# A change to a kernel

A Trainium2 kernel in Tile. Each change is traced through the code before it is run; then its result is given, and at the end why.

## The inputs

From the reference program:

~~~python
D_MODEL = 1024
BATCH = 1
SEQ = 256
DEPTH = 2
N_A = DEPTH // 2
N_B = DEPTH - N_A
H_A = 16
NOPE_A = 64
ROPE_A = 32
V_A = 64
Q_LORA = 768
KV_LORA = 256
WIDTH_A = H_A * V_A
QBLOCK = 128
H_B = 16
HD_B = 64
WIDTH_B = H_B * HD_B
MOBA_BLOCK = 256
MOBA_TOPK = 3
QCHUNK = 8
THETA = 10000.0
LN_EPS = 1e-5
RMS_EPS = 1e-6
ALPHA = (2 * DEPTH) ** 0.25
BETA = (8 * DEPTH) ** (-0.25)
DEPTH_2 = 1
EPS = 1e-6
GRID_W = 64
D_MIX = D_MODEL
GLA_HEADS = 4
GLA_DK = 64
GLA_DV = 128
GLA_KEY_WIDTH = GLA_HEADS * GLA_DK
GLA_WIDTH = GLA_HEADS * GLA_DV
GLA_GATE_RANK = 16
GLA_GATE_NORM = 16.0
GLA_CHUNK = 64
ATT_HEADS = 8
ATT_KV_HEADS = 2
ATT_HEAD_DIM = 64
ATT_WIDTH = ATT_HEADS * ATT_HEAD_DIM
ATT_KV_WIDTH = ATT_KV_HEADS * ATT_HEAD_DIM
Q_BLOCK = 128
ROPE_THETA = 10000.0
N_GROUPS = 8
EXPERTS_PER_GROUP = 8
N_EXPERTS = N_GROUPS * EXPERTS_PER_GROUP
TOP_K = 2
D_EXPERT = 512
MOE_BLOCK = 128
D_IN = 2336
_drawn_inputs = setup_inputs
def setup_inputs(seed=0):
    out = dict(first_inputs(seed))
    for name, value in second_inputs(seed + 1).items():
        if name != "x":
            out[name + "_2"] = value
    return out
def setup_inputs(seed=0):
    import zlib
    import numpy as np
    out = dict(_drawn_inputs(seed))
    spreads = {}
    factors = {'mla_q_norm': 8.0,
     'mla_kv_norm': 8.0,
     'gla_up_fwd_bias_2': 3.324,
     'gla_up_bwd_bias_2': 2.951,
     'gla_out_gain_2': 6.815,
     'q_norm_gain_2': 3.028,
     'k_norm_gain_2': 4.171,
     'att_out_gain_2': 3.177,
     'norm2_gain_2': 2.891,
     'b_group_2': 6.954,
     'b_expert_2': 8.0,
     'final_gain_2': 2.834}
    for name, (base, spread) in spreads.items():
        noise = np.random.default_rng([zlib.crc32(name.encode()), seed]).standard_normal(out[name].shape)
        drawn = base * np.exp(spread * noise) if base else spread * noise
        out[name] = __import__('jax').numpy.asarray(drawn.astype(out[name].dtype))
    for name, factor in factors.items():
        out[name] = (out[name] * factor).astype(out[name].dtype)
    return out
~~~

## The kernel

This version passes the check below. Parts that the changes do not touch are left out, as marked.

~~~python
import math
from contextlib import ExitStack
import numpy as np
import concourse.bass as bass
import concourse.tile as tile
from concourse import mybir
from concourse.bass import ds
F32 = mybir.dt.float32
F32R = mybir.dt.float32r
BF = mybir.dt.bfloat16
I32 = mybir.dt.int32
AF = mybir.ActivationFunctionType
OP = mybir.AluOpType
AX = mybir.AxisListType
PSUM = bass.MemoryType.PSUM
SP = mybir.EngineType.SP
T = 256
D = 1024
ALPHA = 4.0 ** 0.25
LN_EPS = 1e-5
EPS = 1e-6
NEG = -1.0e30
N_EXPERTS = 64
CAP = 32
MAX_EXTRA = 16
RING = 8
RING_ORDER = (3, 5, 2, 4, 7, 1, 0, 6)
NPAIR = RING // 2
NDOWN = 3
NSPLIT = 4
LAST_DOWN = ((0, 3072), (3072, 4096))
def _layout(entries):
    off, table = 0, {}
    for name, n in entries:
        table[name] = (off, n)
        off += n
    return table, off
CA, CA_N = _layout([("mask", 128), ("cosA", 64), ("sinA", 64), ("cosB", 128), ("sinB", 128)])
CC, CC_N = _layout([("M1f", 128), ("M1b", 128), ("M3f", 128), ("M3b", 128), ("M4f", 128), ("M4b", 128),
                    ("chunk", 2), ("mf", 128), ("mb", 128), ("C1", 128), ("C2", 128)])
CM, CM_N = _layout([("strict", 128), ("iota32", 32), ("w64", 64), ("w8", 8), ("u64", 64), ("eid", 64)])
def _consts():
    f = np.float32
    t = np.arange(T, dtype=f)
    def tok(a):
        return a.reshape(2, 128, -1).transpose(1, 0, 2).reshape(128, -1)
    def rope(dim):
        inv = f(10000.0) ** (-np.arange(0, dim, 2, dtype=f) / f(dim))
        ang = t[:, None] * inv[None, :]
        c, s = np.cos(ang), np.sin(ang)
        return tok(np.concatenate([c, c], 1)), tok(np.concatenate([-s, s], 1))
    p = np.arange(128)
    a = np.zeros((128, CA_N), f)
    def put(dst, table, name, v):
        o, n = table[name]
        dst[:, o:o + n] = v
# ... lines 57 to 77 left out
    col = np.tile(np.arange(64), 4).astype(f)
# ... lines 79 to 93 left out
def block_kernel(tc, x, xt, w_in_a, w_ga_a, w_uq, w_ukv, w_o_a, w_moba, w_o_b, ln, cols, w_in_c, w_zk, up_aug,
# ... lines 95 to 97 left out
    V, S, G, PE = nc.vector, nc.scalar, nc.gpsimd, nc.tensor
    dma = nc.sync.dma_start
    ctx = ExitStack()
    def pool(name, bufs, **kw):
        return tc.tile_pool(name=name, bufs=bufs, reuse_waits="tile", **kw)
# ... lines 103 to 105 left out
    def cst(t, table, name, a=0, b=None):
        o, n = table[name]
        return t[:, o + a:o + (n if b is None else b)]
    idle, owner, wanted = list(range(RING)), {}, []
    def raw_slot(dtype=F32):
        i = idle.pop(0 if not wanted else idle.index(wanted.pop(0)))
        s = ring[i].tile([128, 4096], dtype, name="w")
        owner[id(s)] = (i, s)
        return s
    def give(*views):
        for v in views:
            idle.append(owner.pop(id(v))[0])
    def arena_of(s):
        off = [0]
        def take(n, parts=128):
            o = off[0]
            off[0] += n
            assert off[0] <= s.shape[-1]
            return s[:parts, o:o + n]
        owner[id(take)] = (owner.pop(id(s))[0], take) if id(s) in owner else None
        return take
    def arena(dtype=F32):
        return arena_of(raw_slot(dtype))
    rot = {}
    def set_rot(name, views):
        rot[name] = [list(views), 0]
    def turn_of(name):
        r = rot[name]
        r[1] += 1
        return r[0][(r[1] - 1) % len(r[0])]
    def slot(kt, n):
        s = raw_slot()
        v = s[:, :kt * n].rearrange("p (k n) -> p k n", k=kt)
        owner[id(v)] = (owner.pop(id(s))[0], v)
        return v
    def row_bcast(ap, n, off=0):
        return bass.AP(tensor=ap.tensor, offset=ap.offset + off, ap=[[0, 128], [1, n]])
    def dump(name, ap):
        if dbg is not None and name in dbg:
            dma(dbg[name], ap)
# ... lines 146 to 149 left out
    ident = keep.tile([128, 128], F32, name="ident")
    cols_t = keep.tile([128, 40], F32, name="cols_t")
    ones_b = keep.tile([128, 128], BF, name="ones_b")
    res = keep.tile([128, 2, D], F32, name="res")
    cm = keep.tile([128, CM_N], F32, name="cm")
    strict_b = keep.tile([128, 128], BF, name="strict_b")
    io = keep.tile([128, 32], F32, name="io")
    ca = keep.tile([128, CA_N], F32, name="ca")
    ident_b = fk.tile([128, 128], BF, name="ident_b")
    mask_b = fk.tile([128, 128], BF, name="mask_b")
    ones_f = fk.tile([128, 1], F32, name="ones_f")
    V.memset(ones_f, 1.0)
    G.memset(ones_b, 1.0)
    def route_consts():
        dma(cm, cst_m)
        G.tensor_copy(strict_b, cst(cm, CM, "strict"))
        G.tensor_scalar(io, cst(cm, CM, "iota32"), -1000.0, None, op0=OP.add)
    gq_col, gkv_col, g1_col = cols_t[:, 0:6], cols_t[:, 6:8], cols_t[:, 8:16]
    gmix_col, g2_col, g2n_col = cols_t[:, 16:24], cols_t[:, 24:32], cols_t[:, 32:40]
    def rsqrt(pool, dst, src, n):
        t = pool.tile([128, 24], F32, name="rs_t")[:, :n]
        V.tensor_scalar(dst.bitcast(I32), src.bitcast(I32), -0.5, float(0x5F1FFFF9), op0=OP.mult, op1=OP.add)
        c = 0.375 * 0.703952253
        V.tensor_tensor(t, dst, dst, OP.mult)
        V.scalar_tensor_tensor(t, t, -c, src, op0=OP.mult, op1=OP.mult)
        V.scalar_tensor_tensor(dst, t, c * 2.38924456, dst, op0=OP.add, op1=OP.mult)
        V.tensor_tensor(t, dst, dst, OP.mult)
        V.scalar_tensor_tensor(t, t, 64.0 / 9.0, src, op0=OP.mult, op1=OP.mult)
        V.scalar_tensor_tensor(t, t, -10.0 / 3.0, t, op0=OP.add, op1=OP.mult)
        V.scalar_tensor_tensor(dst, t, 5.0, dst, op0=OP.add, op1=OP.mult)
    small = front.enter_context(pool("small", 5))
    ps = front.enter_context(pool("ps", 2, space=PSUM))
    def split_w(w, kt, nn, lo_on=(V,), room=None):
        per = min(kt, max(1, 1024 // nn))
        parts = []
        for k0 in range(0, kt, per):
            n = min(per, kt - k0)
            hi, lo = ((wsp.tile([128, 1024], F32R, name=nm)[:, :n * nn] if room is None else room[i](n * nn))
                      .rearrange("p (k n) -> p k n", k=n) for i, nm in enumerate(("wh", "wl")))
            S.activation(hi, w[:, k0:k0 + n, :], AF.Copy)
            lo_on[len(parts) // per % len(lo_on)].tensor_tensor(lo, w[:, k0:k0 + n, :], hi.bitcast(F32), OP.subtract)
            parts += [(hi[:, i, :], lo[:, i, :]) for i in range(n)]
        return parts
    def new_acc(n, tag="acc"):
        return ps.tile([128, 512], F32, name=tag)[:, :n]
    def mm3(acc, xt, t, parts, k0=0, k1=None):
        xh, xl = xt
        last = len(parts) - 1
        for k in range(k0, last + 1 if k1 is None else k1):
            wh, wl = parts[k]
            a = xh[:, k, t * 128:(t + 1) * 128]
            b = xl[:, k, t * 128:(t + 1) * 128]
            PE.matmul(acc, a, wh, start=k == 0, stop=False)
            PE.matmul(acc, a, wl, start=False, stop=False)
            PE.matmul(acc, b, wh, start=False, stop=k == last)
    def new_xt():
        return (xtp.tile([128, 8, T], F32R, name="xth"), xtp.tile([128, 8, T], F32R, name="xtl"))
    def arena_xt():
        a = arena(F32R)
        return tuple(a(2048).rearrange("p (k t) -> p k t", k=8) for _ in range(2)), a
    def flip_split(src, xt, k0, nk, t, scale=1.0, colscale=None, tag="tp"):
        hi, lo = xt
        sl = slice(t * 128, (t + 1) * 128)
        for j0 in range(0, nk, 4):
            n = min(4, nk - j0)
            pt = ps.tile([128, 512], F32, name=tag).rearrange("p (a b) -> p a b", a=4)
            for j in range(n):
                PE.transpose(pt[:, j, :], src[:, (j0 + j) * 128:(j0 + j + 1) * 128], ident)
            if colscale is None:
                h = hi[:, k0 + j0:k0 + j0 + n, sl]
# ... lines 220 to 232 left out
    def silu2(dst, acc, half=0.5):
        n = acc.shape[-1]
        th = turn_of("th")[:, :n]
        S.activation(th, acc, AF.Tanh, scale=half)
        V.scalar_tensor_tensor(dst, th, 1.0, acc, op0=OP.add, op1=OP.mult)
    flip_n = [0]
    def evac(dst, src):
        flip_n[0] += 1
        if flip_n[0] % 2:
            S.activation(dst, src, AF.Copy)
        else:
            V.tensor_copy(dst, src)
    def attend(n, groups, sums, causal):
        scs = []
        for items, _ in groups:
            m = len(items)
            sc = ps.tile([128, 512], F32, name="sc")[:, :m * n].rearrange("p (m n) -> p m n", m=m)
            if causal:
                PE.matmul(sc[:, :, n - 128:], ident_b, mask_b[:, None, :].to_broadcast([128, m, 128]), start=True, stop=False,
                          skip_group_check=True)
            scs.append(sc)
# ... lines 254 to 259 left out
    def weigh(n, sc, items, scale, sums):
        m = len(items)
        mx = small.tile([128, 4], F32, name="mx")[:, :m]
        nb = small.tile([128, 4], F32, name="nb")[:, :m]
# ... lines 264 to 274 left out
        pt = ps.tile([128, 4, 128], F32, name="tp")
        for j in range(m):
            for c in range(kt):
                PE.transpose(pt[:, j * kt + c, :], p[:, j, c * 128:(c + 1) * 128], ident)
        pT = turn_of("pT").rearrange("p (a b) -> p a b", a=4)
        evac(pT[:, :m * kt, :], pt[:, :m * kt, :])
# ... lines 281 to 283 left out
    def rope(x3, cos, sin, h, half):
        t1 = turn_of("rp")[:, :h * 2 * half].rearrange("p (h d) -> p h d", h=h)
        t2 = turn_of("rp")[:, :h * 2 * half].rearrange("p (h d) -> p h d", h=h)
        cb = cos[:, None, :].to_broadcast([128, h, 2 * half])
        G.tensor_tensor(t1, x3, cb, OP.mult)
        for a, b in ((0, half), (half, 0)):
            G.tensor_tensor(t2[:, :, a:a + half], x3[:, :, b:b + half],
                            sin[:, None, a:a + half].to_broadcast([128, h, half]), OP.mult)
        G.tensor_tensor(x3, t1, t2, OP.add)
    lnw = [None]
    def load_ln(layer):
        if lnw[0] is not None:
            give(lnw[0])
        s = raw_slot()
        dma(s[:, 0:D], row_bcast(ln, D, layer * D))
        dma(s[:, D:2 * D], row_bcast(ln, D, (2 + layer) * D))
        lnw[0] = s
    ln_st = {}
    def add_resid(acc, t, c, stats):
        z = res[:, t, c * 512:(c + 1) * 512]
        V.scalar_tensor_tensor(z, z, ALPHA, acc, op0=OP.mult, op1=OP.add)
        if c == 0:
            ln_st[t] = small.tile([128, 2, 6], F32, name="bst")
        V.bn_stats(ln_st[t][:, c, :], z)
    def layer_norm(t, after_half):
        mv = small.tile([128, 2], F32, name="mv")
        V.bn_aggr(mv, ln_st[t])
        ve = small.tile([128, 1], F32, name="ve")
        V.tensor_scalar(ve, mv[:, 1:2], 1.0, LN_EPS, op0=OP.mult, op1=OP.add)
        r = small.tile([128, 1], F32, name="lnr")
        rsqrt(small, r, ve, 1)
        for c in range(2):
            sl = slice(c * 512, (c + 1) * 512)
            z = res[:, t, sl]
            V.scalar_tensor_tensor(z, z, mv[:, 0:1], lnw[0][:, sl], op0=OP.subtract, op1=OP.mult)
            V.scalar_tensor_tensor(z, z, r, lnw[0][:, D + c * 512:D + (c + 1) * 512], op0=OP.mult, op1=OP.add)
            after_half(t, c)
    def load_out(w_dram):
        return [load(w_dram, c, 8, 512) for c in range(2)]
    def out_proj(ws, oT, done_chunk, done_tile):
        room = arena(F32R), arena(F32R)
        parts = [split_w(ws[0], 8, 512), split_w(ws[1], 8, 512, room=room)]
        give(*ws)
        for t in range(2):
            for c in range(2):
                acc = new_acc(512)
                mm3(acc, oT, t, parts[c])
                done_chunk(acc, t, c)
            done_tile(t)
        give(*room)
    gate2 = fk.tile([128, 2, D], F32, name="gate2")
    xraw, win = raw_slot(), [slot(8, 512), slot(8, 512)]
    xr = xraw[:, :2048].rearrange("p (k t) -> p k t", k=8)
    for c in (1, 0):
# ... lines 338 to 341 left out
        if c:
            dma(cols_t, cols)
    dma(ident, cst_i)
    dma(ca, cst_a)
    wukv = slot(2, 2048)
# ... lines 347 to 352 left out
    give(xraw)
    G.tensor_copy(ident_b, ident)
    G.tensor_copy(mask_b, cst(ca, CA, "mask"))
    (cqh, cql), cq_room = arena_xt()
# ... lines 357 to 361 left out
    for c in (1, 0):
# ... lines 363 to 365 left out
        for k, (wh, wl) in enumerate(parts):
            for f4 in range(4):
                fs = slice(f4 * 128, (f4 + 1) * 128)
                o = accs[f4 // 2][:, f4 % 2, :]
                PE.matmul(o, wh[:, fs], xT[0][:, k, :], start=k == 0 and f4 % 2 == 0, stop=False, skip_group_check=True)
                PE.matmul(o, wh[:, fs], xT[1][:, k, :], start=False, stop=False, skip_group_check=True)
                PE.matmul(o, wl[:, fs], xT[0][:, k, :], start=False, stop=k == 7 and f4 % 2 == 1, skip_group_check=True)
        for f4 in range(4):
            f = c * 4 + f4
# ... lines 375 to 385 left out
    def load(w_dram, c, kt, n):
        w = slot(kt, n)
        dma(w, w_dram[c].rearrange("p (k n) -> p k n", k=kt))
        return w
    def load_gate(c):
        return load(w_ga_a, c, 8, 352)
    def load_uq(g):
        return load(w_uq, g, 6, 384)
# ... lines 394 to 408 left out
    for t in range(2):
        dma(res[:, t, :], x[t * 128:(t + 1) * 128, :])
    gate_chunk(0, gw[0])
    ssp = ps.tile([128, 512], F32, name="pv")
# ... lines 413 to 415 left out
    ms = small.tile([128, 4], F32, name="ms")
    V.tensor_scalar(ms[:, 0:2], ssp[:, 0:2], 1.0 / 768, EPS, op0=OP.mult, op1=OP.add)
    V.tensor_scalar(ms[:, 2:4], ssp[:, 2:4], 1.0 / 256, EPS, op0=OP.mult, op1=OP.add)
    rA = fk.tile([128, 4], F32, name="rA")
    rsqrt(small, rA, ms, 4)
    sA = fk.tile([128, 2], F32, name="sA")
# ... lines 422 to 425 left out
    def finish_group(g, t, pv, sums):
        rs = small.tile([128, 4], F32, name="rs")
        V.reciprocal(rs, sums)
        gs = gate2[:, t, g * 256:(g + 1) * 256].rearrange("p (h d) -> p h d", h=4)
        G.tensor_tensor(gs, gs, rs[:, :, None].to_broadcast([128, 4, 64]), OP.mult)
        V.tensor_tensor(gs, pv.rearrange("p (h d) -> p h d", h=4), gs, OP.mult)
        flip_split(gate2[:, t, g * 256:(g + 1) * 256], oT, 2 * g, 2, t, scale=0.5)
# ... lines 433 to 441 left out
    for g in range(4):
# ... lines 443 to 473 left out
        for t in range(2):
            for src, dst in ((ktok, kT), (qtok, qT)):
                pt = ps.tile([128, 4, 128], F32, name="tp")
                for h in range(4):
                    PE.transpose(pt[0:96, h, :], src[t][:, h, :], ident)
                evac(dst[0:96, :, t * 128:(t + 1) * 128], pt[0:96])
        for t in range(2):
            n = 128 * (t + 1)
            sums = small.tile([128, 4], F32, name="sums")
            pv = ps.tile([128, 512], F32, name="pv")[:, 0:256]
            def item(h):
                return (qT[0:96, h, t * 128:(t + 1) * 128], kT[0:96, h, 0:n], [vtok[c][:, h, :] for c in range(t + 1)],
                        pv[:, h * 64:(h + 1) * 64], h)
# ... lines 487 to 493 left out
    def load_moba(g):
        return load(w_moba, 2 * g, 8, 512), load(w_moba, 2 * g + 1, 8, 512)
    def to_x1T(t, c):
        if x1T[0] is None:
            x1T[0] = new_xt()
        flip_split(res[:, t, c * 512:(c + 1) * 512], x1T[0], 4 * c, 4, t)
    moba_w = {0: load_moba(0)}
    out_proj(wo, oT, lambda acc, t, c: add_resid(acc, t, c, None), lambda t: layer_norm(t, to_x1T))
    give(oT_room)
    dump("x1", res)
    xB = x1T[0]
    oT, oT_room = arena_xt()
# ... lines 506 to 516 left out
    for g in range(4):
# ... lines 518 to 543 left out
        for t in range(2):
            for src, dst in ((ktok, kT), (qtok, qT)):
                pt = ps.tile([128, 4, 128], F32, name="tp")
                for j in range(2):
                    PE.transpose(pt[:, j, :], src[t][:, 2 * j:2 * j + 2, :], ident)
                evac(dst[:, 0:2, t * 128:(t + 1) * 128], pt[:, 0:2, :])
        for t in range(2):
            n = 128 * (t + 1)
            sums = small.tile([128, 4], F32, name="sums")
            pv = ps.tile([128, 512], F32, name="pv")[:, 0:256]
# ... lines 554 to 568 left out
    def to_uT(t, c):
        if uT[0] is None:
            uT[0] = new_xt()
        flip_split(res[:, t, c * 512:(c + 1) * 512], uT[0], 4 * c, 4, t, colscale=g1_col)
    wzk, wqk = load(w_zk, 0, 8, 288), load(w_in_c, 0, 8, 512)
    out_proj(wo, oT, lambda acc, t, c: add_resid(acc, t, c, None), lambda t: layer_norm(t, to_uT))
    give(oT_room, lnw[0])
    dump("x2", res)
    if dbg is not None and "h" not in dbg and "Y" not in dbg and "full" not in dbg:
        front.close()
# ... lines 579 to 598 left out
    r1 = fk.tile([128, 3, 2], F32, name="r1")
    ss1 = fk.tile([128, 2, 2], F32, name="ss1")
    for t in range(2):
        for c in range(2):
            jk = turn_of("jk")
            S.activation(jk, res[:, t, c * 512:(c + 1) * 512], AF.Square, accum_out=ss1[:, t, c:c + 1])
        ms1 = small.tile([128, 1], F32, name="ms1")
        V.tensor_tensor(ms1, ss1[:, t, 0:1], ss1[:, t, 1:2], OP.add)
# ... lines 607 to 610 left out
    def proj_c(w, done, lo_on=(V,)):
        n = w.shape[-1]
        parts = split_w(w, 8, n, lo_on)
        give(w)
        for t in range(2):
            acc = new_acc(n)
            mm3(acc, uT[0], t, parts)
            done(acc, t, r1[:, 0, t:t + 1])
    gg2 = fk.tile([128, 2, 512], F32, name="gg2")
# ... lines 620 to 630 left out
    ssa = fk.tile([128, 2, 10], F32, name="ssa")
    rqk = fk.tile([128, 2, 10], F32, name="rqk")
    sqa = fk.tile([128, 2, 8], F32, name="sqa")
# ... lines 634 to 645 left out
    def turn(x3, n, u, t):
        t2 = turn_of("tu").rearrange("p (h d) -> p h d", h=8)[:, :n]
        t24 = t2.rearrange("p h (i two) -> p h i two", two=2)
        x4 = x3.rearrange("p h (i two) -> p h i two", two=2)
        w2 = tab[:, u, t, 1, :].rearrange("p (i two) -> p i two", two=2)
        for a, b in ((0, 1), (1, 0)):
            G.tensor_tensor(t24[:, :, :, a], x4[:, :, :, b], w2[:, None, :, a].to_broadcast([128, n, 32]), OP.mult)
        t1 = turn_of("tu").rearrange("p (h d) -> p h d", h=8)[:, :n]
        V.tensor_tensor(t1, x3, tab[:, u, t, None, 0, :].to_broadcast([128, n, 64]), OP.mult)
        V.tensor_tensor(x3, t1, t2, OP.add)
    def heads_ready(x3, n, i0, t, r):
        sqt = turn_of("jk").rearrange("p (h d) -> p h d", h=8)[:, :n]
        S.activation(sqt, x3, AF.Square)
        V.tensor_reduce(ssa[:, t, i0:i0 + n], sqt, axis=AX.X, op=OP.add)
        V.tensor_scalar(ssa[:, t, i0:i0 + n], ssa[:, t, i0:i0 + n], 1.0 / 64, EPS, op0=OP.mult, op1=OP.add)
        rsqrt(small, rqk[:, t, i0:i0 + n], ssa[:, t, i0:i0 + n], n)
    def done_aq(acc, t, r):
        x3 = aq[:, t]
        S.activation(x3, acc.rearrange("p (h d) -> p h d", h=8), AF.Copy, scale=r)
        heads_ready(x3, 8, 0, t, r)
        V.tensor_scalar(sqa[:, t, :], rqk[:, t, 0:8], 0.125, None, op0=OP.mult)
        turn(x3, 8, 0, t)
        pt = ps.tile([128, 4, 128], F32, name="tp")
        for j in range(4):
            PE.transpose(pt[:, j, :], x3[:, 2 * j:2 * j + 2, :], ident)
        evac(qTa[:, :, t * 128:(t + 1) * 128], pt)
    def done_akv(acc, t, r):
# ... lines 673 to 680 left out
        pt = ps.tile([128, 4, 128], F32, name="tp")
        for j in range(2):
            PE.transpose(pt[:, j, :], kd[:, j], ident)
        evac(kTa[:, 0:2, t * 128:(t + 1) * 128], pt[:, 0:2, :])
    def done_zk(acc, t, r):
        S.activation(ztok[:, t, :, 0:16], acc[:, 0:32].rearrange("p (d n) -> p d n", d=2), AF.Copy, scale=r)
        pt = ps.tile([128, 4, 128], F32, name="tp")
        for d in range(2):
            PE.transpose(pt[0:17, d, :], ztok[:, t, d, :], ident)
        V.tensor_copy(zT[:, :, t * 128:(t + 1) * 128], pt[0:17, 0:2, :])
        done_akv(acc[:, 32:288], t, r)
# ... lines 692 to 694 left out
    dp = ps.tile([128, 512], F32, name="pv")[:, 0:16].rearrange("p (h n) -> p h n", h=4)
    for t in range(2):
        zp = ps.tile([128, 512], F32, name="sc")
# ... lines 698 to 713 left out
    for t in range(2):
        for nm in ("M1", "M3", "M4"):
            bp = ps.tile([128, 512], F32, name="sc")
# ... lines 717 to 725 left out
    def done_qk(acc, t, r):
        S.activation(gqk[:, t, 0:256], acc[:, 0:256], AF.Copy, scale=r1[:, 1, t:t + 1])
        V.tensor_scalar(gqk[:, t, 256:512], acc[:, 256:512], r, None, op0=OP.mult)
# ... lines 729 to 737 left out
    for t in range(2):
# ... lines 739 to 746 left out
        pt = ps.tile([128, 4, 128], F32, name="tp")
        for h in range(4):
            PE.transpose(pt[:, h, :], q4[:, h], ident)
        evac(q4T[:, :, t * 128:(t + 1) * 128], pt)
        for r in range(2):
            rr = slice(r * 64, r * 64 + 64)
            kp = ps.tile([128, 512], F32, name="pv" if r else "sc").rearrange("p (h v) -> p h v", h=4)
# ... lines 754 to 769 left out
    sso = fk.tile([128, 2, 4], F32, name="sso")
    ro = fk.tile([128, 2, 4], F32, name="ro")
    for t in range(2):
        eT = {}
        for nm, sg, off in (("qe", 1.0, 0), ("ke", -1.0, 256)):
# ... lines 775 to 777 left out
            pt = ps.tile([128, 4, 128], F32, name="tp")
            for i in range(4):
                PE.transpose(pt[:, i, :], e_[:, i * 128:(i + 1) * 128], ident)
            eT[nm] = a3v[t * 4 + (2 if nm == "qe" else 3)].rearrange("p (a b) -> p a b", a=4)
            evac(eT[nm], pt)
        scm = []
        for p_ in range(2):
            pp = slice(p_ * 64, p_ * 64 + 64)
            sc = ps.tile([128, 512], F32, name="sc").rearrange("p (d j c) -> p d j c", d=2, j=2)
            for d in range(2):
                for j in range(2):
                    PE.matmul(sc[:, d, j, :], eT["ke"][pp, d * 2 + j, :], eT["qe"][pp, d * 2 + j, :], start=True, stop=True)
            m_ = a4t[:, 3072 + p_ * 512:3584 + p_ * 512].rearrange("p (d j c) -> p d j c", d=2, j=2)
            G.memset(m_, 0.0)
            for d in range(2):
                V.copy_predicated(m_[:, d], mi[:, d:d + 1, :].to_broadcast([128, 2, 128]), sc[:, d])
            scm.append(m_)
        op = ps.tile([128, 512], F32, name="pv").rearrange("p (h v) -> p h v", h=4)
        for h in range(4):
            j, p_ = divmod(h, 2)
            for d in range(2):
                PE.matmul(op[:, h, :], scm[p_][:, d, j, :], gv[:, t, h * 128:(h + 1) * 128],
                          start=h == 0 and d == 0, stop=False, skip_group_check=True)
        for h in range(4):
            for r in range(2):
                n = 2 * t + r
                PE.matmul(op[r * 64:r * 64 + 64, h, :], q4T[:, h, n * 64:(n + 1) * 64], st[n][:, h, :],
                          start=False, stop=h == 3, skip_group_check=True)
        for h in range(4):
            jk = turn_of("jk")[:, 0:128]
            S.activation(jk, op[:, h, :], AF.Square, accum_out=sso[:, t, h:h + 1])
        V.tensor_copy(mix[:, t, 0:512].rearrange("p (h v) -> p h v", h=4), op)
        V.tensor_scalar(sso[:, t, :], sso[:, t, :], 1.0 / 128, EPS, op0=OP.mult, op1=OP.add)
        rsqrt(small, ro[:, t, :], sso[:, t, :], 4)
        V.tensor_scalar(ro[:, t, :], ro[:, t, :], r1[:, 2, t:t + 1], None, op0=OP.mult)
    give(a1, a2, a3, a4)
    proj_c(waq, done_aq)
    wanted[:] = [6]
    wo = [load(w_out, 0, 8, 512)]
    ssm = fk.tile([128, 2], F32, name="ssm")
    rm = fk.tile([128, 2], F32, name="rm")
    def gqa(t):
        sums = small.tile([128, 8], F32, name="sums8")
        pv = ps.tile([128, 512], F32, name="pv")
        for kvh in range(2):
            groups = []
            for par in range(2):
                pp = slice(par * 64, par * 64 + 64)
                items = []
                for j in range(2):
                    h = 4 * kvh + 2 * j + par
                    items.append((qTa[pp, h // 2, t * 128:(t + 1) * 128], kTa[pp, kvh, :],
                                  [av[:, c, kvh, :] for c in range(2)], pv[:, h * 64:(h + 1) * 64], h))
                h0 = 4 * kvh + par
                groups.append((items, sqa[:, t, h0:h0 + 3:2]))
            attend(T, groups, sums, False)
        rs = small.tile([128, 8], F32, name="rs8")
        V.reciprocal(rs, sums)
        o_ = mix[:, t, 512:1024]
        V.tensor_tensor(o_.rearrange("p (h d) -> p h d", h=8), pv.rearrange("p (h d) -> p h d", h=8),
                        rs[:, :, None].to_broadcast([128, 8, 64]), OP.mult)
        jk = turn_of("jk")
        S.activation(jk, o_, AF.Square, accum_out=ssm[:, t:t + 1])
        V.tensor_scalar(ssm[:, t:t + 1], ssm[:, t:t + 1], 1.0 / 512, EPS, op0=OP.mult, op1=OP.add)
        rsqrt(small, rm[:, t:t + 1], ssm[:, t:t + 1], 1)
        V.tensor_scalar(o_, o_, rm[:, t:t + 1], None, op0=OP.mult)
    gqa(0)
    gqa(1)
    proj_c(wg, lambda acc, t, r: silu2(gg2[:, t], acc, r1[:, 2, t:t + 1]))
    wanted[:] = [0]
    wo.append(load(w_out, 1, 8, 512))
    mixT = new_xt()
    wo_parts = [split_w(w, 8, 512) for w in wo]
    give(*wo)
    for t in range(2):
        g4 = gg2[:, t].rearrange("p (h v) -> p h v", h=4)
        m4 = mix[:, t, 0:512].rearrange("p (h v) -> p h v", h=4)
        G.tensor_tensor(m4, m4, ro[:, t, :, None].to_broadcast([128, 4, 128]), OP.mult)
        V.tensor_tensor(m4, m4, g4, OP.mult)
        flip_split(mix[:, t, 0:512], mixT, 0, 4, t, colscale=gmix_col, tag="acc")
    dump("mix", mix)
    set_rot("hT", [mix[:, 0, 0:512], mix[:, 1, 0:512]])
    set_rot("jk", [mix[:, 0, 512:1024]])
    ssh = fk.tile([128, 2, 2], F32, name="ssh")
    r2 = keep.tile([128, 2], F32, name="r2")
    L = keep.tile([128, 2, 72], F32, name="L")
    wrt = fk.tile([128, 8, 72], F32, name="wrt")
    dma(wrt, w_rt)
    brt = fk.tile([128, 72], F32, name="brt")
    dma(brt, row_bcast(b_rt, 72))
    lps = {}
    def add_h(acc, t, c):
        hsl = res[:, t, c * 512:(c + 1) * 512]
        V.tensor_tensor(hsl, acc, hsl, OP.add)
        jk = turn_of("jk")
        S.activation(jk, hsl, AF.Square, accum_out=ssh[:, t, c:c + 1])
        pt = ps.tile([128, 4, 128], F32, name="tp")
        for j in range(4):
            PE.transpose(pt[:, j, :], hsl[:, j * 128:(j + 1) * 128], ident)
        hT = turn_of("hT").rearrange("p (a b) -> p a b", a=4)
        V.tensor_tensor(hT, pt, g2n_col[:, 4 * c:4 * c + 4, None].to_broadcast([128, 4, 128]), OP.mult)
        if c == 0:
            lps[t] = ps.tile([128, 512], F32, name="pv")[:, 0:72]
        for j in range(4):
            PE.matmul(lps[t], hT[:, j, :], wrt[:, 4 * c + j, :], start=c == 0 and j == 0, stop=c == 1 and j == 3)
        if c == 1:
            ms = small.tile([128, 1], F32, name="ms1")
            V.tensor_tensor(ms, ssh[:, t, 0:1], ssh[:, t, 1:2], OP.add)
            V.tensor_scalar(ms, ms, 1.0 / D, EPS, op0=OP.mult, op1=OP.add)
            rsqrt(small, r2[:, t:t + 1], ms, 1)
            V.scalar_tensor_tensor(L[:, t, :], lps[t], r2[:, t:t + 1], brt, op0=OP.mult, op1=OP.add)
    for c in range(2):
        accs = [new_acc(512) for _ in range(2)]
        for t in range(2):
            mm3(accs[t], mixT, t, wo_parts[c], 0, 4)
        for t in range(2):
            if c == 0:
                flip_split(mix[:, t, 512:1024], mixT, 4, 4, t, colscale=gmix_col)
            mm3(accs[t], mixT, t, wo_parts[c], 4)
            add_h(accs[t], t, c)
    w8, w64 = cst(cm, CM, "w8"), cst(cm, CM, "w64")
    early = arena_of(keep.tile([128, CA_N], F32, name="ca"))
    def tiny(n, name):
        return early(2 * n).rearrange("p (t n) -> p t n", t=2)
    gex, gse, m12, oh0, oh1 = tiny(8, "gex"), tiny(1, "gse"), tiny(2, "m12"), tiny(64, "oh0"), tiny(64, "oh1")
    gmx, eq, wm, e64, ngm = tiny(1, "gmx"), tiny(8, "eq"), tiny(3, "wm"), tiny(64, "e64"), tiny(1, "ngm")
    ex, den, gts = tiny(1, "ex"), tiny(1, "den"), tiny(2, "gts")
    Eb = keep.tile([128, 2, 64], BF, name="Eb")
    def choose(t):
        gl, el, g_, e_, o0, o1 = L[:, t, 0:8], L[:, t, 8:72], eq[:, t], e64[:, t], oh0[:, t], oh1[:, t]
        V.tensor_reduce(gmx[:, t], gl, axis=AX.X, op=OP.max)
        V.scalar_tensor_tensor(g_, gl, gmx[:, t], w8, op0=OP.is_equal, op1=OP.mult)
        V.tensor_reduce(wm[:, t, 0:1], g_, axis=AX.X, op=OP.max)
        V.tensor_scalar(g_, g_, wm[:, t, 0:1], NEG, op0=OP.not_equal, op1=OP.mult)
        V.tensor_tensor(e_.rearrange("p (g e) -> p g e", g=8), el.rearrange("p (g e) -> p g e", g=8),
                        g_[:, :, None].to_broadcast([128, 8, 8]), OP.add)
        V.tensor_reduce(m12[:, t, 0:1], e_, axis=AX.X, op=OP.max)
        V.scalar_tensor_tensor(o0, e_, m12[:, t, 0:1], w64, op0=OP.is_equal, op1=OP.mult)
        V.tensor_reduce(wm[:, t, 1:2], o0, axis=AX.X, op=OP.max)
        V.tensor_scalar(o0, o0, wm[:, t, 1:2], None, op0=OP.is_equal)
        V.scalar_tensor_tensor(e_, o0, 2.0 * NEG, e_, op0=OP.mult, op1=OP.add)
        V.tensor_reduce(m12[:, t, 1:2], e_, axis=AX.X, op=OP.max)
        V.scalar_tensor_tensor(o1, e_, m12[:, t, 1:2], w64, op0=OP.is_equal, op1=OP.mult)
        V.tensor_reduce(wm[:, t, 2:3], o1, axis=AX.X, op=OP.max)
        V.tensor_scalar(o1, o1, wm[:, t, 2:3], None, op0=OP.is_equal)
        V.tensor_tensor(Eb[:, t], o0, o1, OP.add)
    def gate_sums(t):
        G.tensor_scalar(ngm[:, t], gmx[:, t], -1.0, None, op0=OP.mult)
        S.activation(gex[:, t], L[:, t, 0:8], AF.Exp, bias=ngm[:, t], accum_out=gse[:, t])
    choose(0)
    give(b1, b2)
    dump("h", res)
    front.close()
    rings.close()
    if dbg is not None and "Y" not in dbg and "full" not in dbg:
        ctx.close()
        return
    moe = ExitStack()
    if dbg is not None:
        tc.print_pool_usage_by_space(bass.MemoryType.SB)
    pairs = [moe.enter_context(pool(f"pair{i}", 1)) for i in range(NPAIR)]
    downs = moe.enter_context(pool("downs", NDOWN))
    pm = moe.enter_context(pool("pm", 1))
    pw = moe.enter_context(pool("pw", 2))
    yp = moe.enter_context(pool("yp", 1, space=PSUM))
    pq_ = moe.enter_context(pool("pq", 1, space=PSUM))
    n_pair = [0]
    def next_pair():
        i = n_pair[0] % NPAIR
        n_pair[0] += 1
        return pairs[i].tile([128, 8192], F32, name="wa")
    def load_gu(sel, n=1):
        wa = next_pair()
        for i in range(n):
            for u0 in ((0, 4096) if n > 1 else (0,)):
                m = 4096 // n if n > 1 else 8192
                dma(wa[:, u0 + i * m:u0 + (i + 1) * m], w_gu[sel][:, u0 + i * m:u0 + (i + 1) * m])
        return wa.rearrange("p (u k n) -> p u k n", u=2, k=8)
    def load_down(sel, pieces=((0, 4096),)):
        wd = downs.tile([128, 4096], F32, name="wd")
        for a, b in pieces:
            dma(wd[:, a:b], w_down[sel][:, a:b])
        return wd.rearrange("p (c k n) -> p c k n", c=4, k=4)
    hk = [res[:, t, :].rearrange("q (p k) -> q k p", k=8) for t in range(2)]
    Gm = pm.tile([128, 2, 64], F32, name="Gm")
    rk = pm.tile([128, 2, 64], F32, name="rk")
    rank = pm.tile([128, 3, 64], F32, name="rank")
    Y = [yp.tile([128, 2, 2, 256], F32, name=f"Y{h}") for h in range(2)]
    rp = pq_.tile([128, 512], F32, name="mt")[:, 0:192].rearrange("p (t e) -> p t e", t=3)
    def gates():
        for t in range(2):
            gate_sums(t)
            S.activation(ex[:, t], m12[:, t, 0:1], AF.Exp, scale=-1.0, bias=m12[:, t, 1:2])
            V.scalar_tensor_tensor(den[:, t], ex[:, t], 1.0, gse[:, t], op0=OP.add, op1=OP.mult)
            V.reciprocal(gts[:, t, 0:1], den[:, t])
            V.tensor_tensor(gts[:, t, 1:2], gts[:, t, 0:1], ex[:, t], OP.mult)
            V.tensor_scalar(Gm[:, t], oh0[:, t], gts[:, t, 0:1], None, op0=OP.mult)
            V.scalar_tensor_tensor(Gm[:, t], oh1[:, t], gts[:, t, 1:2], Gm[:, t], op0=OP.mult, op1=OP.add)
    def seed():
        for t in range(2):
            for c in range(4):
                PE.matmul(Y[c // 2][:, c % 2, t, :], ident, res[:, t, :].rearrange("p (c j n) -> p j c n", c=4, j=4)[:, c], start=t == 0, stop=False,
                          skip_group_check=True)
    def slots_of(Sg, Sr, g, t):
        V.tensor_tensor(Sg[:, t], rk[:, t, g * 4:(g + 1) * 4, None].to_broadcast([128, 4, 32]),
                        io[:, None, :].to_broadcast([128, 4, 32]), OP.is_equal)
        if cap < CAP:
            V.memset(Sg[:, t, :, cap:], 0.0)
        V.tensor_scalar(Sr[:, t], Sg[:, t].rearrange("p e s -> p (e s)"), r2[:, t:t + 1], None, op0=OP.mult)
    def first_group():
        Sg, Sr = pw.tile([128, 2, 4, 32], F32, name="Sg"), pw.tile([128, 2, 128], F32, name="Sr", bufs=1)
        xg = pw.tile([128, 8, 128], F32, name="xg", bufs=1)
        gp = pq_.tile([128, 512], F32, name="ga")[:, 0:256].rearrange("p (k n) -> p k n", k=8)
        for t in range(2):
            if t == 1:
                choose(1)
                PE.matmul(rp[:, 1, :], strict_b, Eb[:, 1, :], start=False, stop=False, skip_group_check=True)
                PE.matmul(rp[:, 2, :], ones_b, Eb[:, 1, :], start=False, stop=True, skip_group_check=True)
            else:
                PE.matmul(rp[:, 0, :], strict_b, Eb[:, 0, :], start=True, stop=False, skip_group_check=True)
                for u in (1, 2):
                    PE.matmul(rp[:, u, :], ones_b, Eb[:, 0, :], start=False, stop=False, skip_group_check=True)
            V.scalar_tensor_tensor(rk[:, t], Eb[:, t], -1000.0, rp[:, t, :], op0=OP.mult, op1=OP.add)
            slots_of(Sg, Sr, 0, t)
            for k in range(8):
                PE.matmul(gp[:, k, :], hk[t][:, k, :], Sr[:, t, 0:32], start=t == 0 and k == 0, stop=t == 1 and k == 7,
                          skip_group_check=True)
        V.tensor_tensor(xg[:, :, 0:32], gp, g2_col[:, :, None].to_broadcast([128, 8, 32]), OP.mult)
        V.tensor_copy(rank, rp)
        def others():
            seed()
            gather(Sr[:, :, 32:128], xg[:, :, 32:128])
        return (xg, Sg), others
    nov = pm.tile([128, 64], F32, name="nov")
    ntot = pm.tile([128, 1], F32, name="ntot")
    ntot_i = pm.tile([1, 1], I32, name="ntot_i")
    def count_extra():
        V.tensor_scalar(nov, rank[:, 2, :], float(cap), None, op0=OP.is_gt)
        for m in range(cap + CAP, T, CAP):
            V.scalar_tensor_tensor(nov, rank[:, 2, :], float(m), nov, op0=OP.is_gt, op1=OP.add)
        V.tensor_reduce(ntot, nov, axis=AX.X, op=OP.add)
        V.tensor_copy(ntot_i, ntot[0:1, :])
    def gather(Sx, xg):
        n = Sx.shape[-1]
        for k0 in (0, 4):
            gp = pq_.tile([128, 4, 128], F32, name="ga")[:, :, :n]
            for k in range(4):
                for t in range(2):
                    PE.matmul(gp[:, k, :], hk[t][:, k0 + k, :], Sx[:, t, :], start=t == 0, stop=t == 1)
            V.tensor_tensor(xg[:, k0:k0 + 4, :], gp, g2_col[:, k0:k0 + 4, None].to_broadcast([128, 4, n]), OP.mult)
        return xg
    def expert(xg, SG, wa, wd, last, between=None):
        gu = pq_.tile([128, 512], F32, name="gu")[:, 0:256].rearrange("p (u n) -> p u n", u=2)
        for k in range(8):
            for j in range(4):
                PE.matmul(gu[32 * j:32 * j + 32], xg[:, k, :], wa[:, :, k, j * 128:(j + 1) * 128],
                          start=k == 0, stop=k == 7)
        if between is not None:
            between()
        mt = pq_.tile([128, 512], F32, name="mt")
        for t in range(2):
            PE.transpose(mt[:, t * 128:128 + t * 128], SG[:, t, :], ident)
        sgt = pw.tile([128, 256], F32, name="sgt")
        V.tensor_copy(sgt, mt[:, 0:256])
        th = pw.tile([128, 128], F32, name="eth")
        S.activation(th, gu[:, 0, :], AF.Tanh, scale=0.5)
        V.scalar_tensor_tensor(th, th, 1.0, gu[:, 0, :], op0=OP.add, op1=OP.mult)
        V.tensor_tensor(th, th, gu[:, 1, :], OP.mult)
        hT = pw.tile([128, 128], F32, name="hT")
        V.transpose(hT, th.rearrange("p (q c) -> p c q", c=4))
        dn = pq_.tile([128, 512], F32, name="dn")[:, 0:256]
        ys = pw.tile([128, 256], F32, name="ys")
        for c in ((slice(0, 3), slice(3, 4)) if last else (slice(0, 4),)):
            n = slice(64 * c.start, 64 * c.stop)
            for k in range(4):
                for j in range(4):
                    PE.matmul(dn[32 * j:32 * j + 32, n], hT[:, k * 32:(k + 1) * 32], wd[:, c, k, 64 * j:64 * j + 64],
                              start=k == 0, stop=k == 3, skip_group_check=last)
            S.activation(ys[:, n], dn[:, n], AF.Copy, scale=0.5)
            for t in range(2):
                for j in range(4):
                    PE.matmul(Y[j // 2][:, j % 2, t, n], sgt[32 * j:32 * j + 32, t * 128:(t + 1) * 128], ys[32 * j:32 * j + 32, n],
                              start=False, stop=last and t == 1, skip_group_check=True)
    def group(g):
        Sg = pw.tile([128, 2, 4, 32], F32, name="Sg")
        Sr = pw.tile([128, 2, 128], F32, name="Sr", bufs=1)
        for t in range(2):
            slots_of(Sg, Sr, g, t)
        return gather(Sr, pw.tile([128, 8, 128], F32, name="xg", bufs=1)), Sg
    def weighted(Sg, e):
        SG = pw.tile([128, 2, 128], F32, name="SG")
        for t in range(2):
            V.tensor_scalar(SG[:, t].rearrange("p (c s) -> p c s", c=4),
                            Sg[:, t, e % 4, None, :].to_broadcast([128, 4, 32]), Gm[:, t, e:e + 1], None, op0=OP.mult)
        return SG
    def extra_blocks(nb):
        with tc.If(nb > 0):
            nmax = 64 if cap < CAP else MAX_EXTRA
            xpair, room = next_pair(), arena_of(next_pair())
            tp_ = pq_.tile([128, 512], F32, name="mt")
            PE.transpose(tp_[0:64, 0:128], nov, ident)
            novc = room(128, 64)
            V.tensor_copy(novc, tp_[0:64, 0:128])
            ob_p = pq_.tile([128, 512], F32, name="mt")[:, 0:64]
            PE.matmul(ob_p, novc, cst(cm, CM, "u64")[0:64, :], start=True, stop=True)
            ob = room(64)
            V.tensor_copy(ob, ob_p)
            os_ = room(128).rearrange("p (t e) -> p t e", t=2)
            V.scalar_tensor_tensor(os_, ob[:, None, :].to_broadcast([128, 2, 64]), float(CAP), rank[:, 0:2, :],
                                   op0=OP.mult, op1=OP.add)
            ok = room(128).rearrange("p (t e) -> p t e", t=2)
            V.scalar_tensor_tensor(ok, rank[:, 0:2, :], float(cap), Eb, op0=OP.is_ge, op1=OP.mult)
            V.scalar_tensor_tensor(os_, os_, 100000.0 - cap, ok, op0=OP.add, op1=OP.mult)
            V.tensor_scalar(os_, os_, -100000.0, None, op0=OP.add)
            exf = room(64)
            cmp_ = room(64)
            eend = room(64)
            V.tensor_tensor(eend, ob, nov, OP.add)
            exi = room(64, 1).bitcast(I32)
            for b in range(nmax):
                V.tensor_scalar(cmp_, eend, float(b), 0.0, op0=OP.is_le, op1=OP.add, accum_out=exf[:, b:b + 1])
            V.tensor_scalar(exf[:, 0:nmax], exf[:, 0:nmax], 63.0, None, op0=OP.min)
            V.tensor_copy(exi[:, 0:nmax], exf[0:1, 0:nmax])
            cur = room(32)
            V.tensor_copy(cur, cst(cm, CM, "iota32"))
            Sx = room(64).rearrange("p (t s) -> p t s", t=2)
            SGx = room(256).rearrange("p (t c s) -> p t c s", t=2, c=4)
            eq_ = room(1024).rearrange("p (a b) -> p a b", a=16)
            xgx = room(256).rearrange("p (k n) -> p k n", k=8)
            with tc.For_i(0, nb, 1) as i:
                ex = nc.values_load(exi[0:1, ds(i, 1)], engines=[SP], min_val=0, max_val=63)
                dma(xpair, w_gu[ds(ex, 1)].rearrange("e p f -> (e p) f"))
                wa = xpair.rearrange("p (u k n) -> p u k n", u=2, k=8)
                wd = downs.tile([128, 4096], F32, name="wd")
                dma(wd, w_down[ds(ex, 1)].rearrange("e p f -> (e p) f"))
                wd = wd.rearrange("p (c k n) -> p c k n", c=4, k=4)
                for t in range(2):
                    for s0 in (0, 16):
                        V.tensor_tensor(eq_, os_[:, t:t + 1, :].to_broadcast([128, 16, 64]),
                                        cur[:, s0:s0 + 16, None].to_broadcast([128, 16, 64]), OP.is_equal)
                        V.tensor_reduce(Sx[:, t, s0:s0 + 16], eq_, axis=AX.X, op=OP.add)
                        V.tensor_tensor(eq_, eq_, Gm[:, t:t + 1, :].to_broadcast([128, 16, 64]), OP.mult)
                        V.tensor_reduce(SGx[:, t, 0, s0:s0 + 16], eq_, axis=AX.X, op=OP.add)
                    V.tensor_copy(SGx[:, t, 1:4, :], SGx[:, t, 0:1, :].to_broadcast([128, 3, 32]))
                    V.tensor_scalar(Sx[:, t], Sx[:, t], r2[:, t:t + 1], None, op0=OP.mult)
                V.tensor_scalar(cur, cur, float(CAP), None, op0=OP.add)
                xg = gather(Sx, xgx)
                expert(xg, SGx.rearrange("p t c s -> p t (c s)"), wa, wd, False)
    nxt, others = first_group()
    gates()
    dump("Gm", Gm)
    wa = {0: load_gu(0)}
    for e in range(N_EXPERTS):
        if e + 1 < N_EXPERTS:
            wa[e + 1] = load_gu(e + 1, 2 if e + 2 == N_EXPERTS else 1)
        else:
            take = arena_of(next_pair())
            fg, ot = take(D), [take(D) for _ in range(2)]
            dma(fg, row_bcast(final_gain, D))
        wd = load_down(e, LAST_DOWN if e + 1 == N_EXPERTS else ((0, 4096),))
        if e % 4 == 0:
            xg, Sg = nxt
        expert(xg[:, :, (e % 4) * 32:(e % 4 + 1) * 32], weighted(Sg, e), wa.pop(e), wd, e == N_EXPERTS - 1,
               None if e else others)
        if e == 0:
            count_extra()
        if e % 4 == 0 and e + 4 < N_EXPERTS:
            nxt = group(e // 4 + 1)
        if e == 8:
            n_extra = nc.values_load(ntot_i[0:1, 0:1], min_val=0, max_val=512 // 8 if cap < CAP else MAX_EXTRA)
    extra_blocks(n_extra)
    ssf, rf, rt = (pm.tile([128, n], F32, name=nm) for n, nm in ((4, "ssf"), (2, "rf"), (2, "rt")))
    jf = take(1024)
    for t in range(2):
        for h in range(2):
            b = slice(2 - 2 * h, 4 - 2 * h)
            S.activation(jf[:, h * 512:h * 512 + 512].rearrange("p (j n) -> p j n", j=2), Y[h][:, :, t, :], AF.Square,
                         accum_out=ssf[:, 2 * t + h:2 * t + h + 1])
            V.tensor_tensor(ot[t].rearrange("p (c j n) -> p j c n", c=4, j=4)[:, b],
                            Y[1 - h][:, :, t, :].rearrange("p j (c n) -> p j c n", c=4),
                            fg.rearrange("p (c j n) -> p j c n", c=4, j=4)[:, b], OP.mult)
    V.tensor_reduce(rf, ssf.rearrange("p (t h) -> p t h", t=2), axis=AX.X, op=OP.add)
    V.tensor_scalar(rf, rf, 1.0 / D, EPS, op0=OP.mult, op1=OP.add)
    rsqrt(pw, rt, rf, 2)
    for t in range(2):
        V.tensor_scalar(ot[t][:, 0:512], ot[t][:, 0:512], rt[:, t:t + 1], None, op0=OP.mult)
        dma(out[t * 128:(t + 1) * 128, 0:512], ot[t][:, 0:512])
        S.activation(ot[t][:, 512:D], ot[t][:, 512:D], AF.Copy, scale=rt[:, t:t + 1])
        S.dma_start(out[t * 128:(t + 1) * 128, 512:D], ot[t][:, 512:D])
    moe.close()
    ctx.close()
_ORDER = ["x", "xt", "w_in_a", "w_ga_a", "w_uq", "w_ukv", "w_o_a", "w_moba", "w_o_b", "ln", "cols", "w_in_c", "w_zk", "up_aug",
          "qk_gain", "w_out", "w_rt", "b_rt", "w_gu", "w_down", "final_gain", "cst_i", "cst_a", "cst_c", "cst_m"]
def layout(inputs):
    i = {k: np.asarray(v) for k, v in inputs.items()}
    cat = np.concatenate
    def col(v):
        return v.reshape(-1, 128).T
    def tiled(w, n):
        return w.reshape(w.shape[0] // 128, 128, -1, n).transpose(2, 1, 0, 3).reshape(w.shape[1] // n, 128, -1)
    a = {}
    a["x"] = i["x"][0]
    a["xt"] = tiled(i["x"][0].T, T)[0]
    w = i["mla_w_in"][0]
    a["w_in_a"], a["w_ga_a"] = tiled(w[:, :1024], 512), tiled(w[:, 1024:], 352)
    a["w_uq"] = tiled(i["mla_w_uq"][0], 384)
    a["w_ukv"] = tiled(i["mla_w_ukv"][0], 2048)
    a["w_o_a"] = tiled(i["mla_w_o"][0], 512)
    parts = [w[:, u * D + g * 256:u * D + (g + 1) * 256] for g in range(4) for u in range(2)
             for w in (i["moba_w_kv"], i["moba_w_in"][0])]
    a["w_moba"] = tiled(cat(parts, axis=1), 512)
    a["w_o_b"] = tiled(i["moba_w_o"][0], 512)
    a["ln"] = cat([i["ln_g"].reshape(-1), i["ln_b"].reshape(-1)])
    a["cols"] = cat([col(i["mla_q_norm"][0]), col(i["mla_kv_norm"][0]), col(i["norm1_gain_2"][0]),
                     np.repeat(i["gla_out_gain_2"][0][:, None], 4, axis=1), col(i["att_out_gain_2"][0]),
                     i["norm2_gain_2"][0].reshape(128, 8), col(i["norm2_gain_2"][0])], axis=1)
    w = i["w_in_2"][0]
    a["w_in_c"] = tiled(cat([w[:, 0:512], w[:, 512:1024], w[:, 1568:2080], w[:, 1024:1536]], axis=1), 512)
    a["w_zk"] = tiled(cat([w[:, 1536:1568], w[:, 2080:2336]], axis=1), 288)
    a["up_aug"] = np.stack([cat([i["gla_up_fwd_2"][0], i["gla_up_fwd_bias_2"]]),
                            cat([i["gla_up_bwd_2"][0], i["gla_up_bwd_bias_2"]])], axis=1)
    a["qk_gain"] = cat([i["q_norm_gain_2"][0], i["k_norm_gain_2"][0]])
    a["w_out"] = tiled(i["w_out_2"][0], 512)
    a["w_rt"] = cat([i["w_group_2"][0], i["w_expert_2"][0]], axis=1).reshape(8, 128, 72).transpose(1, 0, 2)
    a["b_rt"] = cat([i["b_group_2"][0], i["b_expert_2"][0]])
    a["w_gu"] = np.stack([i[n][0].reshape(N_EXPERTS, 128, 4096) for n in ("w_gate_2", "w_up_2")], axis=2).reshape(N_EXPERTS, 128, 8192)
    a["w_down"] = i["w_down_2"][0].reshape(N_EXPERTS, 128, 4, 4, 256).transpose(0, 1, 3, 2, 4).reshape(N_EXPERTS, 128, 4096)
    a["final_gain"] = i["final_gain_2"]
    a["cst_i"], a["cst_a"], a["cst_c"], a["cst_m"] = _consts()
    return {k: np.ascontiguousarray(a[k]) for k in _ORDER}
def kernel(**inputs):
    import concourse.bacc as bacc
    from concourse.bass_utils import run_bass_kernel_spmd
    arrays = layout(inputs)
    nc = bacc.Bacc("TRN2", target_bir_lowering=False, num_devices=1)
    args, feed = [], {}
    for name in _ORDER:
        a = arrays[name]
        feed[f"in_{name}_dram"] = a
        args.append(nc.dram_tensor(f"in_{name}_dram", a.shape, mybir.dt.from_np(a.dtype), kind="ExternalInput").ap())
    args.append(nc.dram_tensor("out_0_dram", (T, D), F32, kind="ExternalOutput").ap())
    with tile.TileContext(nc) as tc:
        block_kernel(tc, *args)
    r = run_bass_kernel_spmd(nc, [feed], core_ids=[0])
    return r.results[0]["out_0_dram"].reshape(1, T, D)
~~~

## The check

Each version is built for the chip and then run in the instruction-level simulator with its race detector on. The run must end, and the outputs must be finite and agree with the reference within bounds. A version can fail by a data race, a semaphore race, a deadlock, NaN or inf, wrong values, a read of memory that it has not written, or a refusal by the build. The simulator fills memory that was never written with NaN and refuses most reads of bytes that still belong to an earlier tile. Tile gives a tile its slot at its first write; tiles of one tag take their slots in the order in which the code first writes them, while other ready work may be reordered; a deadlock over slots is found when the kernel is built. The race detector takes semaphore waits and drains, with what follows from them, as order. Queue order serves between TensorE's matmuls and transposes, except in the row-tile case below; on another engine it does not order a compute instruction's write after an earlier compute instruction's read, whatever the distance. It also counts as data races, when nothing orders them, two engines on one PSUM bank and 32-partition quadrant, reads included; two matmuls from different row tiles of one tiling mode into one bank and quadrant; and two Pool instructions in which different Q7 cores both read or both write the same 16 partitions, the cores being counted from each operand's start partition. A wait on an engine's compute instruction covers its earlier compute instructions. Most reads of SBUF or PSUM bytes last written under another tensor's name are refused, padding included.

## Change 1, to the kernel above

~~~diff
--- before.py
+++ after.py
@@ -974,9 +974,11 @@
             V.tensor_scalar(Gm[:, t], oh0[:, t], gts[:, t, 0:1], None, op0=OP.mult)
             V.scalar_tensor_tensor(Gm[:, t], oh1[:, t], gts[:, t, 1:2], Gm[:, t], op0=OP.mult, op1=OP.add)
     def seed():
+        diag = pw.tile([128, 8, 128], F32, name="xg", bufs=1)[:, 0, :]
+        G.tensor_copy(diag, ident)
         for t in range(2):
             for c in range(4):
-                PE.matmul(Y[c // 2][:, c % 2, t, :], ident, res[:, t, :].rearrange("p (c j n) -> p j c n", c=4, j=4)[:, c], start=t == 0, stop=False,
+                PE.matmul(Y[c // 2][:, c % 2, t, :], diag, res[:, t, :].rearrange("p (c j n) -> p j c n", c=4, j=4)[:, c], start=t == 0, stop=False,
                           skip_group_check=True)
     def slots_of(Sg, Sr, g, t):
         V.tensor_tensor(Sg[:, t], rk[:, t, g * 4:(g + 1) * 4, None].to_broadcast([128, 4, 32]),
@@ -1006,8 +1008,9 @@
         V.tensor_copy(rank, rp)
         def others():
             seed()
-            gather(Sr[:, :, 32:128], xg[:, :, 32:128])
-        return (xg, Sg), others
+            rest = pw.tile([128, 8, 128], F32, name="xg", bufs=1)
+            nxt[0] = gather(Sr, rest)
+        return [xg, Sg], others
     nov = pm.tile([128, 64], F32, name="nov")
     ntot = pm.tile([128, 1], F32, name="ntot")
     ntot_i = pm.tile([1, 1], I32, name="ntot_i")
~~~

### Trace

1. Hunks in order.
 - `seed()`: a new tile `diag`, a [128,128] slice of a fresh `pw` tile of tag "xg" (bufs=1), written by `G.tensor_copy(diag, ident)`. It replaces `ident` as stationary operand of the eight seed matmuls into Y.
 - `others()`: a third "xg" tile, `rest`, takes a gather of the whole `Sr` (128 columns). `nxt[0]` is rebound to it, and columns 32:128 of the first `xg` lose their writer.
 - `first_group` returns a list instead of a tuple.

2. Legality of `diag`. Pool copies fp32 from SBUF to SBUF, and `ident` lives in `keep`, loaded by `dma(ident, cst_i)`. Row step 1024 elements, inner step 1. It is an ordinary stationary operand with the same values, so Y's seed is numerically unchanged. This closes.

3. The gather with n=128: `gp = pq_.tile([128, 4, 128]...)[:, :, :n]` is 2 KiB, one bank. `group` already has this shape. `Sr[:, t, :]` is filled in all 128 columns by `slots_of(Sg, Sr, 0, t)`. This closes.

4. Python names. `nxt` inside `others` is the enclosing function's variable, set by `nxt, others = first_group()`, so `nxt[0] = ...` is legal on a list when `others` runs. The question is who reads `nxt[0]` afterwards.

5. Trip e=0. `if e % 4 == 0: xg, Sg = nxt` runs first and binds `xg` to the first tile. Then `expert(xg[:, :, 0:32], ...)` issues its 32 gu matmuls and calls `between()`, which is `others`. That changes list element 0 to `rest`, but the local `xg` stays on the first tile. Back in the loop, `nxt = group(e // 4 + 1)` replaces the whole list. `rest` therefore has no reader at all.

6. Trips e=1, 2, 3. `e % 4` is 1, 2, 3, so `xg` is not rebound. The experts receive columns 32:64, 64:96 and 96:128 of the first tile. Its writers are now only `V.tensor_tensor(xg[:, :, 0:32], gp, ...)` in `first_group`. The removed `gather(Sr[:, :, 32:128], xg[:, :, 32:128])` was the only writer of the other 96 columns in each k. So `PE.matmul(gu[...], xg[:, k, :], ...)` of expert 1 has an operand that nobody wrote under this name. `pw` opened after `front.close()` and `rings.close()`; its bytes are either virgin or last written under another tensor's name.

7. Does a deadlock over slots come first? The first `xg` is released only after all its accessors, including the gu matmuls of experts 1 to 3, while `diag` wants that single slot. `diag`'s copy, the seed and `rest` must therefore wait for those reads. A cycle needs one of these reads to depend on the seed.
 - gu of expert 1 needs the "gu" slot, freed when expert 0's tanh and two V products have read it; none needs Y.
 - gu of expert 2 needs expert 1's same three operations; "eth" has two buffers.
 - gu of expert 3 needs expert 2's `th`, whose slot is freed by expert 0's `V.transpose(hT, ...)`. That writes `hT`, without Y.
 - Weights: `wa` for 1, 2, 3 sit in pairs 1, 2, 3, which need no earlier expert's release.
 - `sgt` and `ys` of expert 2 wait for expert 0's Y matmuls, and those follow the seed, but no gu matmul up to expert 3 needs either.
 So no data or slot dependency closes a ring, given that ready work may pass blocked work. If the scheduler kept TensorE in written order, the seed matmuls would stand before expert 1's gu and the build would find a deadlock. That remains the competing outcome.

8. Later trips. e=4 unpacks `group(1)`, a fully gathered tile with its own Sg. Tag order is first `xg`, `diag`, `rest`, `group(1)`; `rest` waits for the seed's reads of `diag`, and group 1's tile for `rest`'s writes. These slots turn over normally.

9. Ranking. The certain fault is that experts 1 to 3 read 96 unwritten columns per k of the first `xg`, because unpacking precedes the rebinding of `nxt[0]`. By step 7 these reads can be scheduled ahead of `diag`, so the simulator meets them as reads of memory not written under that name. A build-time deadlock over the one "xg" slot is second, dependent on how far the scheduler moves gu matmuls ahead. Forecast: an unwritten read.

Verdict before the run: it reads memory that it has not written, or goes out of bounds (chance of passing: 2 in 100).

### Result

The version read memory that it had not written, or went out of bounds.

~~~text
RuntimeError: Attempt to read data for sbuf tensor xg_4258 (id: 455) accessed memory that's potentially conflicting with
  - gate2_110 (line 334, 
~~~

## Trying a fix

Step 6 found this fault: experts 1 to 3 read unwritten columns of the first `xg`, evidently `xg_4258` (id 455). Its bytes last belonged to `gate2_110`, whose line 334 the cut message gives. The repair must hand `rest` to `xg` before `group(1)` replaces `nxt`.

~~~diff
--- before.py
+++ after.py
@@ -1144,4 +1144,5 @@
                None if e else others)
         if e == 0:
+            xg = nxt[0]
             count_extra()
         if e % 4 == 0 and e + 4 < N_EXPERTS:
~~~

Experts 1 to 3 now read `rest`, which `gather` fills in all eight k and 128 columns. The first `xg` keeps only expert 0's reads, of the 32 columns written, so `diag` can take the slot after them. `rest` follows the seed, and group 1's tile follows expert 3, as that tile did in the passing kernel. No space is added. The risk left is a slot cycle through the extra turnover of the single "xg" buffer; none is found. Chance of passing: 90 in 100.

The patched version passed the check.

The run confirms that binding `xg` to `nxt[0]` ends the refused read, and that the build finds no slot cycle over the single "xg" buffer; the patched version was not run on a chip. The patch cures the fault and gives up no part of the change: `diag`, the full gather and the list all stay. Columns 0:32 of `rest` are still gathered without a reader.

## Why change 1 failed

The deciding rule comes from the check and the message: most reads of SBUF or PSUM bytes last written under another tensor's name are refused, this read of `xg` among them. Before the change, `gather(Sr[:, :, 32:128], xg[:, :, 32:128])` filled the other columns of the very tile that `xg` already named, so the early unpacking did no harm. By the code a chip would be harmed too: three experts would multiply leftover bytes (not run).

The trace in hindsight. Steps 5 and 6 decided it, and both hold. The result settles the alternative in step 6, "either virgin or last written under another tensor's name", for the second. It also settles the competing outcome of step 7, since the build found no deadlock over the single "xg" slot; that step had rested on how far the scheduler moves ready work. The wait behind that outcome is absent from the patched version: with `xg = nxt[0]` the first tile is last read by expert 0's gu matmuls, so `diag` no longer waits on experts 1 to 3.

To carry over. When a change moves the filling of part of a tile into a fresh tile handed over through a mutable container, check when each consumer bound its name: one unpacked before the rebinding still reads the old tile, whose remaining columns then need a writer of their own.
